# A change to a kernel

A Trainium2 kernel in Tile for eight cores. Each change is traced through the code before it is run; then its result is given, and at the end why.

## The inputs

From the reference program:

~~~python
D_MODEL = 1024
BATCH = 1
SEQ = 1024
DEPTH = 2
GRID_W = 64
CTX_LEN = 256
Q_BLOCK = 128
ROPE_THETA = 10000.0
EPS = 1e-6
N_EVEN = (DEPTH + 1) // 2
N_ODD = DEPTH // 2
A_HEADS = 8
A_Q_LORA = 256
A_KV_LORA = 128
A_NOPE = 64
A_ROPE = 32
A_QK = A_NOPE + A_ROPE
A_V = 64
A_WIDTH = A_HEADS * A_V
B_HEADS = 4
B_D = 64
B_V = 2 * B_D
B_WIDTH = B_HEADS * B_V
E_SIZES = (A_Q_LORA, A_KV_LORA, A_ROPE, A_WIDTH,
           2 * B_HEADS * B_D, 2 * B_HEADS * B_D, B_WIDTH, B_WIDTH)
E_IN = sum(E_SIZES)
E_MIX = A_WIDTH + B_WIDTH
C_HEADS = 8
C_KV_HEADS = 2
C_HD = 128
C_WIDTH = C_HEADS * C_HD
O_SIZES = (C_WIDTH, C_KV_HEADS * C_HD, C_KV_HEADS * C_HD, C_WIDTH)
O_IN = sum(O_SIZES)
kernel_name = 'hybrid_mla_diff_gqa_prefix_trunk'
_drawn_inputs = setup_float32
def setup_float32(seed: int = 0) -> dict:
    key = jax.random.key(0)
    ks = iter(jax.random.split(key, 40))
    def nrm(shape, scale):
        return jax.random.normal(next(ks), shape, jnp.float32) * scale
    def gain(shape):
        return 1.0 + nrm(shape, 0.05)
    D = D_MODEL
    NE, NO = N_EVEN, N_ODD
    inputs = {}
    inputs['x'] = nrm((BATCH, SEQ, D), 1.0)
    inputs['c'] = nrm((BATCH, D), 1.0)
    inputs['ctx'] = nrm((BATCH, CTX_LEN, D), 1.0)
    inputs['c_ctx'] = nrm((D,), 1.0)
    inputs['e_norm_g'] = gain((NE, D))
    inputs['e_w_mod'] = nrm((NE, D, 3 * D), 0.5 * D ** -0.5)
    inputs['e_b_mod'] = nrm((NE, 3 * D), 0.02)
    inputs['e_w_in'] = nrm((NE, D, E_IN), D ** -0.5)
    inputs['a_g_cq'] = gain((NE, A_Q_LORA))
    inputs['a_w_uq'] = nrm((NE, A_Q_LORA, A_HEADS * A_QK), A_Q_LORA ** -0.5)
    inputs['a_g_ckv'] = gain((NE, A_KV_LORA))
    inputs['a_w_ukv'] = nrm((NE, A_KV_LORA, A_HEADS * (A_NOPE + A_V)), A_KV_LORA ** -0.5)
    inputs['a_g_qn'] = gain((NE, A_QK))
    inputs['a_g_kn'] = gain((NE, A_QK))
    inputs['b_g_qn'] = gain((NE, B_D))
    inputs['b_g_kn'] = gain((NE, B_D))
    inputs['b_lam_q1'] = nrm((NE, B_D), 0.1)
    inputs['b_lam_k1'] = nrm((NE, B_D), 0.1)
    inputs['b_lam_q2'] = nrm((NE, B_D), 0.1)
    inputs['b_lam_k2'] = nrm((NE, B_D), 0.1)
    inputs['b_g_out'] = gain((NE, B_V))
    inputs['e_w_out'] = nrm((NE, E_MIX, D), E_MIX ** -0.5)
    inputs['o_norm_g'] = gain((NO, D))
    inputs['o_w_mod'] = nrm((NO, D, 3 * D), 0.5 * D ** -0.5)
    inputs['o_b_mod'] = nrm((NO, 3 * D), 0.02)
    inputs['o_w_in'] = nrm((NO, D, O_IN), D ** -0.5)
    inputs['c_g_qn'] = gain((NO, C_HD))
    inputs['c_g_kn'] = gain((NO, C_HD))
    inputs['o_w_out'] = nrm((NO, C_WIDTH, D), C_WIDTH ** -0.5)
    return inputs
def setup_float32(seed=0):
    import zlib
    import numpy as np
    out = dict(_drawn_inputs(seed))
    spreads = {}
    factors = {'ctx': 4.675,
     'e_norm_g': 8.0,
     'e_b_mod': 4.424,
     'a_g_cq': 8.0,
     'a_w_uq': 5.027,
     'a_g_ckv': 8.0,
     'a_g_qn': 8.0,
     'a_g_kn': 8.0,
     'b_g_qn': 8.0,
     'b_g_kn': 8.0,
     'b_lam_q1': 8.0,
     'b_lam_q2': 8.0,
     'b_lam_k2': 8.0,
     'b_g_out': 8.0,
     'o_norm_g': 8.0,
     'o_b_mod': 8.0,
     'c_g_qn': 8.0,
     'c_g_kn': 8.0}
    for name, (base, spread) in spreads.items():
        noise = np.random.default_rng([zlib.crc32(name.encode()), seed]).standard_normal(out[name].shape)
        drawn = base * np.exp(spread * noise) if base else spread * noise
        out[name] = __import__('jax').numpy.asarray(drawn.astype(out[name].dtype))
    for name, factor in factors.items():
        out[name] = (out[name] * factor).astype(out[name].dtype)
    return out
def setup_inputs():
    return {k: jnp.asarray(v).astype(jnp.bfloat16) for k, v in setup_float32(0).items()}
~~~

## The kernel

This version passes the check below. Parts that the changes do not touch are left out, as marked.

~~~python
import math
from contextlib import ExitStack
import numpy as np
from concourse import bass, masks, mybir
F = mybir.dt.float32
FR = mybir.dt.float32r
H = mybir.dt.float16
BF = mybir.dt.bfloat16
ACT = mybir.ActivationFunctionType
OP = mybir.AluOpType
AX = mybir.AxisListType
RG = [list(range(8))]
EPS = 1e-6
GRID_W = 64
LAM_INIT = 0.8 - 0.6 * math.exp(-0.3 * 0)
# ... lines 16 to 30 left out
def _slot_tables(dim):
    half = dim // 2
# ... lines 33 to 35 left out
def kernel(tc, ins, outs):
    nc = tc.nc
    out = outs[0]
    v, a, g, te, sy = nc.vector, nc.scalar, nc.gpsimd, nc.tensor, nc.sync
# ... lines 40 to 42 left out
    tabC = nc.inline_tensor(
        np.concatenate([np.cos(angC), np.sin(angC)], -1).astype(np.float32), name="rope_c"
    )
# ... lines 46 to 52 stand in the diff
            "smrow": "ROB", "wuq": "qTA2", "wukv": "kTA2", "csA": "OA", "RVC": "ROA",
# ... lines 54 to 60 stand in the diff
            "wmod0": 40960, "ln0": 40960, "ln128": 42496, "ct32": 44032, "sqs": 45952,
        }
        def T(shape, dt, name, pool=sp, tag=None):
            key = tag or name
            if key in OFFS:
                return ar.tile(shape, dt, name=name, tag=name, offset=OFFS[key])
            return pool.tile(shape, dt, name=name, tag=TAGS.get(key, key))
        PSP = {}
        PSP["S"] = stack.enter_context(tc.psum_pool(name="Sp", bufs=2, reuse_waits="tile"))
        PSP["T"] = stack.enter_context(tc.psum_pool(name="Tp", bufs=4, reuse_waits="tile"))
        def S_tile():
            return PSP["S"].tile([128, 1024], F, name="S", tag="S")
        def T_tile(dt=F):
            return PSP["T"].tile([128, 512 if dt is F else 1024], dt, name="T", tag="T")
        def after(later, earlier):
            tc.add_manual_dep(
                later.ins,
                earlier.ins.name,
                mybir.DependencyInfo(mybir.DependencyClass.Sync, mybir.DependencyReason.DATA),
                reason="keep the DMA queues free for the exchange",
            )
# ... lines 82 to 91 stand in the diff
        vec_rows(vec, 8, "c_ctx", 8)
        sy.dma_start(out=wmod[0][:], in_=ins["e_w_mod"][0].rearrange("(k p) c -> p k c", p=128))
        sy.dma_start(out=bmod[:, 0:384], in_=ins["e_b_mod"][:, :])
        xl = T([128, 1024], BF, "xl")
        xc = T([32, 1024], BF, "xc")
        sy.dma_start(out=xl[:], in_=ins["x"][0])
        sy.dma_start(out=xc[:], in_=ins["ctx"][0])
        win = T([128, 8, 1952], BF, "win")
# ... lines 100 to 109 stand in the diff
        csA = T([128, 2, 10, 16], F, "csA")
        csB = T([128, 2, 10, 32], F, "csB")
        csC = T([128, 2, 64], F, "csC")
        SM = {}
        off = 0
        for key, n in (
            ("b_g_qn", 64),
# ... lines 117 to 121 left out
            ("a_g_qn", 96),
            ("a_g_kn", 96),
            ("b_g_out", 128),
            ("c_g_qn", 128),
            ("c_g_kn", 128),
        ):
            SM[key] = (off, n)
# ... lines 129 to 135 stand in the diff
                (csB[:].rearrange("p a b c -> p (a b c)"), tabB[:, :]),
                (csA[:].rearrange("p a b c -> p (a b c)"), tabA[:, :]),
                (win[:, :, 0:416], winsrc[:, :, 0:416]),
                (win[:, :, 1440:1952], winsrc[:, :, 1952:2464]),
# ... lines 140 to 149 stand in the diff
        idb = T([128, 128], BF, "idb")
        idh = T([128, 128], H, "idh")
        v.tensor_copy(idb[:], idf[:])
        v.tensor_copy(idh[:], idf[:])
        ones = T([128, 128], FR, "ones")
        ones_f = T([128, 128], F, "ones_f")
        v.memset(ones_f[:], 1.0)
        v.tensor_copy(ones[:], ones_f[:])
        onesb = T([1, 128], BF, "onesb")
# ... lines 159 to 168 left out
        def silu_parts(dst, src, tmp):
            a.activation(tmp, src, ACT.Exp, scale=-1.0)
            v.tensor_scalar(tmp, tmp, 1e18, 1.0, OP.min, OP.add)
            a.activation(tmp, tmp, ACT.Ln)
            a.activation(tmp, tmp, ACT.Exp, scale=-1.0)
            v.tensor_tensor(dst, src, tmp, OP.mult)
# ... lines 175 to 189 left out
        mall = [T([128, 24, 2], F, f"mall{l}") for l in range(2)]
        def modulation(l):
            mps = T_tile()
            for t in range(3):
                o = mps[:, t * 4 : t * 4 + 4]
                for k in range(8):
                    te.matmul(o, wmod[l][:, k, t * 128 : (t + 1) * 128], sT[:, :, :, k], start=(k == 0), stop=False)
                te.matmul(o, bmod[:, l * 384 + t * 128 : l * 384 + (t + 1) * 128], sel[:], start=False, stop=True)
            m4 = T([128, 3, 2, 2], F, f"m4_{l}")
            v.tensor_copy(m4[:].rearrange("p a b c -> p (a b c)"), mps[:, 0:12])
            ml = T([128, 3, 2], F, f"ml{l}")
            v.tensor_tensor(ml[:], m4[:, :, 0, :], m4[:, :, 1, :], OP.add)
            with tc.collective(replica_groups=RG, shared_outs=[mall[l][:]], sems=1) as cc:
                inc = cc.remote_dma_broadcast_einops(
                    mall[l][:].rearrange("p (r t) w -> p r (t w)", r=8),
                    ml[:].rearrange("p t w -> p (t w)"),
                    remote_sem=cc.sems[0],
                    repeat="R p f -> S p R f",
                )
                cc.wait_inc(cc.sems[0], inc, acquire=[mall[l][:]])
            return cc.triggers[-1]
        am = [T([128, 8, 2], F, f"am{l}") for l in range(2)]
        def scale_shift(l):
            gn = gT[:, 8 * l : 8 * l + 8].unsqueeze(2).broadcast_to([128, 8, 2])
            v.scalar_tensor_tensor(am[l][:], mall[l][:, 8:16, :], 1.0, gn, OP.add, OP.mult)
# ... lines 215 to 228 stand in the diff
        hf = T([128, 8, 160], F, "hf")
        hhi = T([128, 8, 160], H, "hhi")
        hlo = T([128, 8, 160], H, "hlo")
        KG = ((0, 3), (3, 3), (6, 2))
        xpss = []
        for k0, n in KG:
            xps = T_tile()
# ... lines 236 to 297 stand in the diff
                for k in range(8):
                    lhs = hp[:, k, 0:128] if lat else hp[:, k, 128:160]
                    te.matmul(
                        ps, lhs, w(k), start=(k == 0 and i == 0), stop=(k == 7 and i == len(parts) - 1),
                        tile_position=tp,
                    )
        def W(c0, c1):
            return lambda k: win[:, k, c0:c1]
        XB = T([128, 8, 128], F, "XB")
        XA = T([128, 8, 192], F, "XA")
        XV = T([128, 8, 194], H, "XV")
        xb = T([32, 8, 128], F, "xb")
        xa = T([32, 8, 192], F, "xa")
        xv_ = T([32, 8, 194], H, "xv_")
        for t_ in (XV, xv_):
            v.memset(t_[:, :, 64:65], 1.0)
            v.memset(t_[:, :, 193:194], 1.0)
        RA = T([128, 10, 192], F, "RA")
        RV = T([128, 10, 194], H, "RV")
        def to_heads(lat, cx, dst):
            with tc.collective(replica_groups=RG, shared_outs=[dst[:]], sems=1) as cc:
                i1 = cc.remote_dma_broadcast_einops(
                    dst[:, 2:10, :], lat[:], remote_sem=cc.sems[0], rearrange="R p S f -> S p R f"
                )
                i2 = cc.remote_dma_broadcast_einops(
                    dst[:, 0:2, :],
                    cx[:],
                    remote_sem=cc.sems[0],
                    rearrange="R (t p) S f -> S (R p) t f", sizes={"t": 2},
                )
                cc.wait_inc(cc.sems[0], i1 + i2, acquire=[dst[:]])
            return cc.triggers[-1]
# ... lines 330 to 337 stand in the diff
            for k in range(8):
                for j in (1, 2, 0, 3):
                    c0, c1, pr = chunks[j]
                    if i and not pr:
                        continue
                    te.matmul(
                        c0c[32 * j : 32 * j + 32, 0 : c1 - c0], (hhi, hlo)[i][:, k, 128:160], win[:, k, c0:c1],
                        start=(k == 0 and i == 0), stop=(k == 7 and (i == 1 or not pr)),
                        tile_position=(0, 32 * j),
# ... lines 347 to 349 left out
        RB = T([128, 10, 128], F, "RB")
# ... lines 351 to 354 left out
        chi = T([128, 3, 160], H, "chi")
        clo = T([128, 3, 160], H, "clo")
        sqs = T([128, 256], F, "sqs")
        gc = gT[:, 16:19]
        def latents(ps, p, t0, kr):
            st = T([128, 2], F, f"lst{t0}")
# ... lines 361 to 382 left out
        def sum_squares(R, d, name):
            src = R[:].rearrange("p s (w d) -> p (s w) d", d=d)
            sq = T([128, 20, d], F, "sq" + name, tag="sqh")
            sq_ = a.activation(sq[:], src, ACT.Square)
            ss = T([128, 20], F, "ss" + name)
            return sq, ss, sq_
        def sum_reduce(sq, ss):
            return v.reduce_sum(out=ss[:], in_=sq[:], axis=AX.X)
        def inv_rms(ss, d, name):
            rs = T([128, 20], F, "rs" + name)
            rsqrt_mean(rs[:], ss[:], d)
            return rs[:].rearrange("p (s w) -> p s w", w=2)
        def rope(eng, src, C, Sn, half, tmp, dst):
            eng.tensor_tensor(tmp[:, :, 0:half], src[:, :, half : 2 * half], Sn[:, :, 0:half], OP.mult)
            eng.tensor_tensor(tmp[:, :, half:], src[:, :, 0:half], Sn[:, :, half:], OP.mult)
            eng.tensor_tensor(src, src, C, OP.mult)
            eng.tensor_tensor(dst, src, tmp, OP.add)
        ncopy = [0]
        def transposed(src, dst, ident, dt):
            per = 4 if dt is F else 8
            for s0 in range(0, 10, per):
                n = min(per, 10 - s0)
                tp = T_tile(dt)
                for s in range(n):
                    te.transpose(tp[:, s * 128 : (s + 1) * 128], src[:, s0 + s, :], ident[:])
                ncopy[0] += 1
# ... lines 409 to 414 stand in the diff
        sum_reduce(sqB, ssB)
        latents(c0l, 128, 0, XA)
        rsB = inv_rms(ssB, 64, "B")
        for i in range(2):
            (a.copy if i == 0 else v.tensor_copy)(
                XV[:, i:8:2, 65:193], clv[:].rearrange("p (s d) -> p s d", s=4)
            )
# ... lines 422 to 431 stand in the diff
        uc = T_tile()
        ups = [
            (ul[:, 0:384], lambda k: wuq[:, k, 0:384], (0, 1), 0, 384),
# ... lines 435 to 438 left out
        for ps, w, ks, j, n in ups:
# ... lines 440 to 442 left out
        for i in range(4):
            for ps, w, ks, j, n in ups:
                seq = [(k, cp) for k in ks for cp in (chi, clo)]
                if i < len(seq):
                    k, cp = seq[i]
                    te.matmul(
                        uc[32 * j : 32 * j + 32, 0:n], cp[:, k, 128:160], w(k),
                        start=(i == 0), stop=(i == len(seq) - 1), tile_position=(0, 32 * j),
                    )
        for j in range(2):
            hs = slice(4 * j, 4 * j + 4)
            kvl = (ul1[:], ul2[:])[j].rearrange("p (s d) -> p s d", s=4)
# ... lines 455 to 465 stand in the diff
        kTB = T([128, 1280], FR, "kTB")
        for j in range(2):
            hs = slice(4 * j, 4 * j + 4)
            kvl = (ul1[:], ul2[:])[j].rearrange("p (s d) -> p s d", s=4)
# ... lines 470 to 483 stand in the diff
            def qk(o, s_, c0, n):
                te.matmul(o, qT[0:d, s_ * 128 : (s_ + 1) * 128], kT[0:d, c0 : c0 + n], start=True, stop=True)
            if nk == 10:
                for i, s_ in enumerate(slots):
                    S = S_tile()
# ... lines 489 to 525 stand in the diff
                m = min(per, len(slots) - i0)
                O = T_tile()
                Ov = O[:, 0 : m * (width + 1)].rearrange("p (s d) -> p s d", s=m)
                for i in range(m):
                    for k in range(nk):
                        te.matmul(
# ... lines 532 to 542 stand in the diff
        roa = T([32, 8, 64], H, "roa")
        def to_tokens(src, lat, cx):
            with tc.collective(replica_groups=RG, shared_outs=[lat[:], cx[:]], sems=1) as cc:
                i1 = cc.remote_dma_broadcast_einops(
                    lat[:], src[:, 2:10, :], remote_sem=cc.sems[0], rearrange="R p S f -> S p R f"
                )
                i2 = cc.remote_dma_broadcast_einops(
                    cx[:],
                    src[:, 0:2, :],
                    remote_sem=cc.sems[0],
# ... lines 553 to 653 stand in the diff
            ob = T([128, 4, 128], F, f"ob{t0}")
            o2 = rb_[:].rearrange("p (h i) d -> p h i d", i=2)
            v.scalar_tensor_tensor(ob[0:p], o2[:, :, 1, :], nlam[0:p, :], o2[:, :, 0, :], OP.mult, OP.add)
            sq = T([128, 4, 128], F, f"obq{t0}")
            a.activation(sq[0:p], ob[0:p], ACT.Square)
            ss = T([128, 4], F, f"obs{t0}")
# ... lines 660 to 687 left out
        sy.dma_start(out=wout1[:], in_=ins["o_w_out"][0].rearrange("(k p) c -> p k c", p=128))
# ... lines 689 to 696 left out
        h1 = T([128, 8, 160], H, "h1")
        for k in range(8):
            v.tensor_tensor(xn1[:, k, :], x1T[:, k, :], rs1[:], OP.mult)
            for w, t0, t1 in REG:
# ... lines 701 to 705 left out
                else:
                    a.activation(
                        h1[:, k, t0:t1], xn1[:, k, t0:t1], ACT.Identity,
                        scale=am1[:, k, w : w + 1], bias=mall[1][:, k, w : w + 1],
# ... lines 710 to 721 left out
        VL = T([128, 2, 129], H, "VL")
        VC = T([32, 2, 129], H, "VC")
# ... lines 724 to 740 left out
        kf = T([128, 2, 128], H, "kf")
        kc = T([64, 128], H, "kc")
# ... lines 743 to 756 left out
        kTl = T([128, 2, 160], H, "kTl")
# ... lines 758 to 763 left out
        RK = T([128, 8, 2, 160], H, "RK")
        RVL = T([128, 8, 2, 129], H, "RVL")
        RVC = T([128, 2, 2, 129], H, "RVC")
        with tc.collective(replica_groups=RG, shared_outs=[RK[:], RVL[:], RVC[:]], sems=2) as cc:
            i1 = cc.remote_dma_broadcast_einops(
                RK[:].rearrange("p r h t -> p r (h t)"), kTl[:].rearrange("p h t -> p (h t)"),
                remote_sem=cc.sems[0], repeat="R p f -> S p R f",
            )
            i2 = cc.remote_dma_broadcast_einops(
                RVL[:].rearrange("p r h d -> p r (h d)"), VL[:].rearrange("p h d -> p (h d)"), remote_sem=cc.sems[1], repeat="R p f -> S p R f",
            )
            i3 = cc.remote_dma_broadcast_einops(
                RVC[:].rearrange("p t h d -> p t (h d)"), VC[:].rearrange("p h d -> p (h d)"), remote_sem=cc.sems[1], repeat="R (t p) f -> S (R p) t f", sizes={"t": 2},
            )
            cc.wait_inc(cc.sems[0], i1, acquire=[RK[:]])
            cc.wait_inc(cc.sems[1], i2 + i3, acquire=[RVL[:], RVC[:]])
# ... lines 780 to 792 left out
        v.reduce_sum(out=qst[:], in_=q1s[:], axis=AX.X)
# ... lines 794 to 892 left out
        with tc.collective(replica_groups=RG, shared_outs=[allr[:]], sems=1) as cc:
            inc = cc.remote_dma_broadcast_einops(allr[:], res[:], remote_sem=cc.sems[0], repeat="R p f -> S p R f")
            cc.wait_inc(cc.sems[0], inc, acquire=[allr[:]])
        sy.dma_start(out=out[0].rearrange("(r p) d -> p r d", p=128), in_=allr[:])
~~~

## The check

Each version is built for the chip and then run in the instruction-level simulator with its race detector on. The run must end, and the outputs must be finite and agree with the reference within bounds. A version can fail by a data race, a semaphore race, a deadlock, NaN or inf, wrong values, a read of memory that it has not written, or a refusal by the build. The simulator fills memory that was never written with NaN and refuses most reads of bytes that still belong to an earlier tile. Tile gives a tile its slot at its first write; tiles of one tag take their slots in the order in which the code first writes them, while other ready work may be reordered; a deadlock over slots is found when the kernel is built.

## Change 1, to the kernel above

~~~diff
--- before.py
+++ after.py
@@ -46,7 +46,7 @@
     pid = nc.sync.partition_id()
     with tc.sbuf_pool(name="main", bufs=1) as sp, tc.sbuf_pool(name="arena", bufs=1) as ar, tc.sbuf_pool(name="rot", bufs=2) as rot, ExitStack() as stack:
         TAGS = {
-            "ones_f": "SC", "kTl": "roa", "VC": "chi", "kf": "clo", "hf": "Qc", "sqT": "kTA", "xn": "qTA", "yT": "hhi", "h1": "hlo", "RK": "qTB", "RVL": "kTB",
+            "ones_f": "SC", "dh128": "kc", "dl128": "GN", "dh32": "CC", "dl32": "SC", "gout": "VL", "kTl": "roa", "VC": "chi", "kf": "clo", "hf": "Qc", "sqT": "kTA", "xn": "qTA", "yT": "hhi", "h1": "hlo", "RK": "qTB", "RVL": "kTB",
             "x1T": "CB", "rf": "SB", "csB": "OB", "lamt": "VL", "kcq": "csC", "q1": "RA", "q1s": "RB", "q1f": "rnd", "qT1": "XV", "G1": "GL",
             "ob0": "rnd", "obq0": "Kc", "obq128": "Qc", "ob128": "CA", "y0": "xl", "y128": "xc", "y1": "xl",
             "y1T": "xc", "x1t": "Qc", "gbc": "Kc", "kn": "xv_", "kt_": "SA", "ksq": "ROB", "res": "rob",
@@ -54,7 +54,7 @@
         }
         OFFS = {
             "wgate": 0, "win1g": 32768, "wmod1": 0, "wout1": 0,
-            "xsl": 16384, "xsc": 20480, "xsq": 24576,
+            "xsq": 24576, "gtc": 22528,
             "XA": 16384, "xa": 22528, "gt": 28672, "Q2": 16384, "K2": 18944, "rndk": 21504, "wout": 16384,
             "XB": 32768, "xb": 36864, "sqh": 32768, "gt1": 16384,
             "PT0": 6144, "PT1": 49152, "P_0": 49152, "P_1": 51712, "Pt_0": 54272, "Pt_1": 56832,
@@ -82,10 +82,10 @@
         a.preload_act_table_set("natural_log_exp_and_others")
         vec = T([16, 128], BF, "vec")
         vecg = T([19, 128], BF, "vecg")
-        def vec_rows(dst, row, key, n):
+        def vec_rows(dst, row, key, n, eng=sy):
             src = ins[key]
             src = src[0, :] if len(src.shape) == 2 else src[:]
-            sy.dma_start(out=dst[row : row + n, :], in_=src.rearrange("(k p) -> k p", p=128))
+            eng.dma_start(out=dst[row : row + n, :], in_=src.rearrange("(k p) -> k p", p=128))
         wmod = [T([128, 8, 384], BF, "wmod0"), None]
         bmod = T([1, 768], BF, "bmod")
         vec_rows(vec, 0, "c", 8)
@@ -100,10 +100,10 @@
         wgate = T([128, 8, 1024], BF, "wgate")
         winsrc = ins["e_w_in"][0].rearrange("(k p) c -> p k c", p=128)
         sy.dma_start(out=win[:, :, 416:928], in_=winsrc[:, :, 928:1440])
-        vec_rows(vecg, 0, "e_norm_g", 8)
-        vec_rows(vecg, 8, "o_norm_g", 8)
-        vec_rows(vecg, 16, "a_g_cq", 2)
-        vec_rows(vecg, 18, "a_g_ckv", 1)
+        vec_rows(vecg, 0, "e_norm_g", 8, g)
+        vec_rows(vecg, 8, "o_norm_g", 8, g)
+        vec_rows(vecg, 16, "a_g_cq", 2, g)
+        vec_rows(vecg, 18, "a_g_ckv", 1, g)
         sy.dma_start(out=bmod[:, 384:768], in_=ins["o_b_mod"][:, :])
         wuq = T([128, 2, 768], BF, "wuq")
         wukv = T([128, 1024], BF, "wukv")
@@ -129,7 +129,7 @@
             off += n
         smrow = T([1, off], BF, "smrow")
         for key, (o, n) in SM.items():
-            sy.dma_start(out=smrow[:, o : o + n], in_=ins[key][:, :])
+            g.dma_start(out=smrow[:, o : o + n], in_=ins[key][:, :])
         def rest_of_loads(gate):
             for o_, i_ in (
                 (win[:, :, 928:1440], winsrc[:, :, 1440:1952]),
@@ -140,10 +140,10 @@
                 (wuq[:], ins["a_w_uq"][0].rearrange("(k p) c -> p k c", p=128)),
                 (wukv[:], ins["a_w_ukv"][0]),
                 (csC[:].rearrange("p a b -> p (a b)"), tabC[bass.ds(pid * 128, 128), :]),
-                (wgate[:, :, 0:512], winsrc[:, :, 416:928]),
             ):
                 after(sy.dma_start(out=o_, in_=i_), gate)
         def gate_loads(gate):
+            after(sy.dma_start(out=wgate[:, :, 0:512], in_=winsrc[:, :, 416:928]), gate)
             after(sy.dma_start(out=wgate[:, :, 512:1024], in_=winsrc[:, :, 2464:2976]), gate)
         idf = T([128, 128], F, "idf")
         masks.make_identity(nc, idf[:])
@@ -215,14 +215,17 @@
             return am[l]
         rest_of_loads(modulation(0))
         REG = ((0, 0, 128), (1, 128, 160))
-        xsl = T([128, 1024], F, "xsl")
-        xsc = T([32, 1024], F, "xsc")
         xsq = T([128, 1024], F, "xsq")
-        for src, dst, p in ((xl, xsl, 128), (xc, xsc, 32)):
+        diags = []
+        for src, p in ((xl, 128), (xc, 32)):
             xst = T([128, 1], F, f"xst{p}")
             a.activation(xsq[0:p], src[:], ACT.Square, accum_out=xst[0:p, :])
             rsqrt_mean(xst[0:p, :], xst[0:p, :], 1024)
-            v.tensor_scalar(dst[:], src[:], xst[0:p, :], None, OP.mult)
+            dh = T([128, 128], H, f"dh{p}")
+            dl = T([128, 128], H, f"dl{p}")
+            v.tensor_scalar(dh[0:p, 0:p], idf[0:p, 0:p], xst[0:p, :], None, OP.mult)
+            v.scalar_tensor_tensor(dl[0:p, 0:p], idf[0:p, 0:p], xst[0:p, :], dh[0:p, 0:p], OP.mult, OP.subtract)
+            diags.append((dh, dl))
         gps = T_tile(BF)
         te.transpose(gps[:, 0:19], vecg[:], idb[0:19, 0:19])
         v.tensor_copy(gT[:], gps[:, 0:19])
@@ -236,62 +239,28 @@
             xpss.append(xps)
             for k in range(k0, k0 + n):
                 c = (k - k0) * 160
-                te.transpose(xps[:, c : c + 128], xsl[:, k * 128 : (k + 1) * 128], idf[:])
-                te.transpose(xps[:, c + 128 : c + 160], xsc[:, k * 128 : (k + 1) * 128], idf[0:32, 0:32])
+                for src, (dh, dl), p, t0 in ((xl, diags[0], 128, 0), (xc, diags[1], 32, 128)):
+                    for i, dg_ in enumerate((dh, dl)):
+                        te.matmul(
+                            xps[:, c + t0 : c + t0 + p], src[:, k * 128 : (k + 1) * 128], dg_[0:p, 0:p],
+                            start=(i == 0), stop=(i == 1),
+                        )
         am0 = scale_shift(0)
-        def bc(t_, k0, n, m):
-            return t_[:, k0 : k0 + n, 0:1].broadcast_to([128, n, m])
+        def bc(t_, w, k0, n, m):
+            return t_[:, k0 : k0 + n, w : w + 1].broadcast_to([128, n, m])
         for (k0, n), xps in zip(KG, xpss):
             ks = slice(k0, k0 + n)
             xv = xps[:, 0 : n * 160].rearrange("p (k t) -> p k t", k=n)
-            v.tensor_tensor(hf[:, ks, 0:128], xv[:, :, 0:128], bc(am0, k0, n, 128), OP.mult)
-            v.tensor_tensor(hf[:, ks, 0:128], hf[:, ks, 0:128], bc(mall[0], k0, n, 128), OP.add)
-            for k in range(k0, k0 + n):
-                a.activation(
-                    hf[:, k, 128:160], xv[:, k - k0, 128:160], ACT.Identity,
-                    scale=am0[:, k, 1:2], bias=mall[0][:, k, 1:2],
-                )
+            for w, t0, t1 in REG:
+                v.tensor_tensor(hf[:, ks, t0:t1], xv[:, :, t0:t1], bc(am0, w, k0, n, t1 - t0), OP.mult)
+            for w, t0, t1 in REG:
+                v.tensor_tensor(hf[:, ks, t0:t1], hf[:, ks, t0:t1], bc(mall[0], w, k0, n, t1 - t0), OP.add)
             a.copy(hhi[:, ks, :], hf[:, ks, :])
-            (g if k0 == 3 else v).tensor_tensor(hlo[:, ks, :], hf[:, ks, :], hhi[:, ks, :], OP.subtract)
-        smps = S_tile()
-        for o in range(0, off, 512):
-            n = min(512, off - o)
-            te.matmul(smps[:, o : o + n], onesb[:], smrow[:, o : o + n], start=True, stop=True)
+            g.tensor_tensor(hlo[:, ks, :], hf[:, ks, :], hhi[:, ks, :], OP.subtract)
         sm = T([128, off], F, "sm")
-        a.copy(sm[:], smps[:, 0:off])
         def SV(key, lo=0, hi=None):
             o, n = SM[key]
             return sm[:, o + lo : o + (n if hi is None else hi)]
-        lamt = T([128, 2, 64], F, "lamt")
-        lamd = T([128, 4], F, "lamd")
-        v.tensor_tensor(lamt[:, 0, :], SV("b_lam_q1"), SV("b_lam_k1"), OP.mult)
-        v.tensor_tensor(lamt[:, 1, :], SV("b_lam_q2"), SV("b_lam_k2"), OP.mult)
-        v.reduce_sum(out=lamd[:, 0:2], in_=lamt[:], axis=AX.X)
-        a.activation(lamd[:, 0:2], lamd[:, 0:2], ACT.Exp)
-        nlam = T([128, 1], F, "nlam")
-        v.tensor_tensor(nlam[:], lamd[:, 1:2], lamd[:, 0:1], OP.subtract)
-        v.tensor_scalar(nlam[:], nlam[:], -LAM_INIT, None, OP.add)
-        def rope_tables(name, cs, nslot, half, keys, lo):
-            n = len(keys)
-            C = T([128, nslot, n, 2 * half], F, "C" + name)
-            Sn = T([128, nslot, n, 2 * half], F, "S" + name)
-            for i, (key, sc) in enumerate(keys):
-                for hf_ in range(2):
-                    own = SV(key, lo + hf_ * half, lo + (hf_ + 1) * half).unsqueeze(1).broadcast_to([128, nslot, half])
-                    oth = SV(key, lo + (1 - hf_) * half, lo + (2 - hf_) * half)
-                    oth = oth.unsqueeze(1).broadcast_to([128, nslot, half])
-                    d = slice(hf_ * half, (hf_ + 1) * half)
-                    v.scalar_tensor_tensor(C[:, :, i, d], cs[0], sc, own, OP.mult, OP.mult)
-                    v.scalar_tensor_tensor(Sn[:, :, i, d], cs[1], -sc if hf_ == 0 else sc, oth, OP.mult, OP.mult)
-            return C, Sn
-        CB, SB = rope_tables(
-            "B", (csB[:, 0], csB[:, 1]), 10, 32, (("b_g_qn", 64**-0.5), ("b_g_kn", 1.0)), 0
-        )
-        CA, SA = rope_tables(
-            "A", (csA[:, 0], csA[:, 1]), 10, 16, (("a_g_qn", 96**-0.5), ("a_g_kn", 1.0)), 64
-        )
-        GN = T([128, 64], F, "GN")
-        v.scalar_tensor_tensor(GN[:], SV("a_g_qn", 0, 64), 96**-0.5, SV("a_g_kn", 0, 64), OP.mult, OP.mult)
         def proj(ps, w, precise, lat=True, tp=None):
             parts = (hhi, hlo) if precise else (hhi,)
             for i, hp in enumerate(parts):
@@ -330,8 +299,46 @@
         cl = S_tile()
         for j in range(2):
             proj(cl[:, j * 512 : (j + 1) * 512], W(416 + 512 * j, 928 + 512 * j), True)
-        a.copy(XB[:, :, 0:64], cl[:, 0:512].rearrange("p (s d) -> p s d", s=8))
+            if j == 0:
+                a.copy(XB[:, :, 0:64], cl[:, 0:512].rearrange("p (s d) -> p s d", s=8))
+                smps = S_tile()
+                for o in range(0, off, 512):
+                    n = min(512, off - o)
+                    te.matmul(smps[:, o : o + n], onesb[:], smrow[:, o : o + n], start=True, stop=True)
+                a.copy(sm[:], smps[:, 0:off])
         v.tensor_copy(XB[:, :, 64:128], cl[:, 512:1024].rearrange("p (s d) -> p s d", s=8))
+        lamt = T([128, 2, 64], F, "lamt")
+        lamd = T([128, 4], F, "lamd")
+        v.tensor_tensor(lamt[:, 0, :], SV("b_lam_q1"), SV("b_lam_k1"), OP.mult)
+        v.tensor_tensor(lamt[:, 1, :], SV("b_lam_q2"), SV("b_lam_k2"), OP.mult)
+        v.reduce_sum(out=lamd[:, 0:2], in_=lamt[:], axis=AX.X)
+        a.activation(lamd[:, 0:2], lamd[:, 0:2], ACT.Exp)
+        nlam = T([128, 1], F, "nlam")
+        v.tensor_tensor(nlam[:], lamd[:, 1:2], lamd[:, 0:1], OP.subtract)
+        v.tensor_scalar(nlam[:], nlam[:], -LAM_INIT, None, OP.add)
+        def rope_tables(name, cs, nslot, half, keys, lo):
+            n = len(keys)
+            C = T([128, nslot, n, 2 * half], F, "C" + name)
+            Sn = T([128, nslot, n, 2 * half], F, "S" + name)
+            for i, (key, sc) in enumerate(keys):
+                for hf_ in range(2):
+                    own = SV(key, lo + hf_ * half, lo + (hf_ + 1) * half).unsqueeze(1).broadcast_to([128, nslot, half])
+                    oth = SV(key, lo + (1 - hf_) * half, lo + (2 - hf_) * half)
+                    oth = oth.unsqueeze(1).broadcast_to([128, nslot, half])
+                    d = slice(hf_ * half, (hf_ + 1) * half)
+                    v.scalar_tensor_tensor(C[:, :, i, d], cs[0], sc, own, OP.mult, OP.mult)
+                    v.scalar_tensor_tensor(Sn[:, :, i, d], cs[1], -sc if hf_ == 0 else sc, oth, OP.mult, OP.mult)
+            return C, Sn
+        gout = T([128, 128], F, "gout")
+        v.tensor_scalar(gout[:], SV("b_g_out"), 1.0 - LAM_INIT, None, OP.mult)
+        CB, SB = rope_tables(
+            "B", (csB[:, 0], csB[:, 1]), 10, 32, (("b_g_qn", 64**-0.5), ("b_g_kn", 1.0)), 0
+        )
+        CA, SA = rope_tables(
+            "A", (csA[:, 0], csA[:, 1]), 10, 16, (("a_g_qn", 96**-0.5), ("a_g_kn", 1.0)), 64
+        )
+        GN = T([128, 64], F, "GN")
+        v.scalar_tensor_tensor(GN[:], SV("a_g_qn", 0, 64), 96**-0.5, SV("a_g_kn", 0, 64), OP.mult, OP.mult)
         c0c = T_tile()
         chunks = ((0, 416, True), (416, 928, True), (928, 1440, True), (1440, 1952, False))
         for i in range(2):
@@ -409,6 +416,7 @@
                 (a.copy if ncopy[0] % 2 else v.tensor_copy)(
                     dst[:, s0 * 128 : (s0 + n) * 128], tp[:, 0 : n * 128]
                 )
+                yield
         rnd = T([128, 10, 96], FR, "rnd")
         rndf = rnd[:].bitcast(F)
         sqB, ssB, _ = sum_squares(RB, 64, "B")
@@ -422,10 +430,15 @@
         QB = T([128, 10, 128], F, "QB", tag="Qc")
         KB = T([128, 10, 128], F, "KB", tag="Kc")
         tmpB = T([128, 10, 2, 64], F, "tmpB", tag="sqh")
-        for i, (eng, dst) in enumerate(((v, QB), (g, KB))):
+        v.tensor_tensor(
+            RB[:].rearrange("p s (w d) -> p s w d", w=2), RB[:].rearrange("p s (w d) -> p s w d", w=2),
+            rsB.unsqueeze(3).broadcast_to([128, 10, 2, 64]), OP.mult,
+        )
+        for i, (eng, dst) in ((1, (g, KB)), (0, (v, QB))):
             src = RB[:, :, 64 * i : 64 * i + 64]
-            eng.tensor_tensor(src, src, rsB[:, :, i : i + 1].broadcast_to([128, 10, 64]), OP.mult)
             rope(eng, src, CB[:, :, i, :], SB[:, :, i, :], 32, tmpB[:, :, i, :], dst[:, :, 0:64])
+        v.tensor_copy(rnd[:, :, 0:64], QB[:, :, 0:64])
+        v.tensor_tensor(QB[:, :, 64:128], QB[:, :, 0:64], rndf[:, :, 0:64], OP.subtract)
         ul = S_tile()
         ul1 = T_tile()
         ul2 = T_tile()
@@ -455,11 +468,9 @@
             kvc = uc[64 + 32 * j : 96 + 32 * j, :].rearrange("p (s d) -> p s d", s=4)
             a.copy(XA[:, hs, 0:96], ul[:, 512 * j : 512 * j + 384].rearrange("p (s d) -> p s d", s=4))
             a.copy(XA[:, hs, 96:160], kvl[:, :, 0:64])
-            a.copy(xa[:, hs, 0:96], uc[32 * j : 32 * j + 32, 0:384].rearrange("p (s d) -> p s d", s=4))
+            v.tensor_copy(xa[:, hs, 0:96], uc[32 * j : 32 * j + 32, 0:384].rearrange("p (s d) -> p s d", s=4))
             v.tensor_copy(xa[:, hs, 96:160], kvc[:, :, 0:64])
         to_heads(XA, xa, RA)
-        v.tensor_copy(rnd[:, :, 0:64], QB[:, :, 0:64])
-        v.tensor_tensor(QB[:, :, 64:128], QB[:, :, 0:64], rndf[:, :, 0:64], OP.subtract)
         a.copy(KB[:, :, 65:128], KB[:, :, 1:64])
         g.memset(KB[:, :, 64:65], 1.0)
         qTB = T([128, 1280], FR, "qTB")
@@ -470,14 +481,17 @@
             kvc = uc[64 + 32 * j : 96 + 32 * j, :].rearrange("p (s d) -> p s d", s=4)
             a.copy(XV[:, hs, 0:64], kvl[:, :, 64:128])
             v.tensor_copy(xv_[:, hs, 0:64], kvc[:, :, 64:128])
-        to_heads(XV, xv_, RV)
-        transposed(QB, qTB, idf, F)
-        transposed(KB, kTB, idf, F)
-        startup.close()
+        rv_sent = to_heads(XV, xv_, RV)
+        for _ in transposed(QB, qTB, idf, F):
+            pass
+        for _ in transposed(KB, kTB, idf, F):
+            pass
         OB = T([128, 10, 128], H, "OB")
         OA = T([128, 10, 64], H, "OA")
         nb = [0]
-        def row_max(qT, kT, d, slots, nk):
+        BATCHES = ((range(0, 2), 2), (range(2, 6), 10), (range(6, 10), 10))
+        def row_max(qT, kT, d, b):
+            slots, nk = BATCHES[b]
             ns = len(slots)
             nmx = T([128, 4], BF, "nmx", rot)
             nmp = T([128, 2, 4], F, "nmp", rot)
@@ -489,37 +503,27 @@
                     for j in range(2):
                         qk(S[:, j * 512 : (j + 1) * 512], s_, 256 + j * 512, 512)
                     v.reduce_max(out=nmp[:, 0, i : i + 1], in_=S[:], axis=AX.X, negate=True)
+                    yield
             S = S_tile()
             for i, s_ in enumerate(slots):
                 qk(S[:, i * 256 : (i + 1) * 256], s_, 0, 256)
-            last = v.reduce_max(
+            v.reduce_max(
                 out=nmp[:, 1, 0:ns], in_=S[:, 0 : ns * 256].rearrange("p (s k) -> p s k", s=ns), axis=AX.X, negate=True
             )
             if nk == 10:
                 v.tensor_tensor(nmx[:, 0:ns], nmp[:, 0, 0:ns], nmp[:, 1, 0:ns], OP.min)
             else:
                 v.tensor_copy(nmx[:, 0:ns], nmp[:, 1, 0:ns])
+            yield
             mr = T_tile()
-            for i in range(len(slots)):
+            for i in range(ns):
                 te.matmul(
                     mr[d : d + 1, i * 128 : (i + 1) * 128], nmx[:, i : i + 1], idb[:], start=True, stop=True,
                     tile_position=(0, d),
                 )
-            n = len(slots) * 128
-            return last, a.copy(qT[d : d + 1, slots[0] * 128 : slots[0] * 128 + n], mr[d : d + 1, 0:n])
-        def probs(passes, slots, nk):
-            PT = T([128, 10, 512], H, f"PT{nb[0] % 2}")
-            nb[0] += 1
-            q0, n = slots[0] * 128, len(slots) * 128
-            for k in range(nk):
-                st = T_tile()
-                for i, (qT, kT) in enumerate(passes):
-                    te.matmul(
-                        st[:, 0:n], kT[:, k * 128 : (k + 1) * 128], qT[:, q0 : q0 + n],
-                        start=(i == 0), stop=(i == len(passes) - 1),
-                    )
-                a.activation(PT[:, k, 0:n], st[:, 0:n], ACT.Exp)
-            return PT
+            n = ns * 128
+            a.copy(qT[d : d + 1, slots[0] * 128 : slots[0] * 128 + n], mr[d : d + 1, 0:n])
+            yield
         def values(PT, slots, nk, v0, width, dst):
             per = 2 if width == 128 else 4
             for i0 in range(0, len(slots), per):
@@ -532,11 +536,49 @@
                             Ov[:, i, :], PT[:, k, (i0 + i) * 128 : (i0 + i + 1) * 128], RV[:, k, v0 : v0 + width + 1],
                             start=(k == 0), stop=(k == nk - 1),
                         )
+                        yield
                 rz = T([128, 4], F, "rz4", rot)
                 v.reciprocal(rz[:, 0:m], Ov[:, :, width])
                 for i in range(m):
                     a.activation(dst[:, slots[0] + i0 + i, :], Ov[:, i, 0:width], ACT.Copy, scale=rz[:, i : i + 1])
-        BATCHES = ((range(0, 2), 2), (range(2, 6), 10), (range(6, 10), 10))
+                yield
+        def take(gen, n=10**6):
+            for _ in range(n):
+                if next(gen, StopIteration) is StopIteration:
+                    return
+        def weave(main, side, ratio):
+            acc = 0.0
+            for _ in main:
+                acc += ratio
+                take(side, int(acc))
+                acc -= int(acc)
+        def chain(*gens):
+            for x_ in gens:
+                for _ in x_:
+                    yield
+        nPT = [0]
+        def soft_values(passes, v0, width, dst):
+            pv = iter(())
+            for slots, nk in BATCHES:
+                PT = T([128, 10, 512], H, f"PT{nPT[0] % 2}")
+                nPT[0] += 1
+                q0, n = slots[0] * 128, len(slots) * 128
+                for k in range(nk):
+                    st = T_tile()
+                    for i, (qT, kT) in enumerate(passes):
+                        te.matmul(
+                            st[:, 0:n], kT[:, k * 128 : (k + 1) * 128], qT[:, q0 : q0 + n],
+                            start=(i == 0), stop=(i == len(passes) - 1),
+                        )
+                    a.activation(PT[:, k, 0:n], st[:, 0:n], ACT.Exp)
+                    if k:
+                        take(pv, 5)
+                    yield
+                take(pv)
+                pv = values(PT, slots, nk, v0, width, dst)
+            while next(pv, StopIteration) is not StopIteration:
+                take(pv, 5)
+                yield
         ROB = T([128, 8, 128], H, "ROB")
         ROA = T([128, 8, 64], H, "ROA")
         rob = T([32, 8, 128], H, "rob")
@@ -553,101 +595,149 @@
                     rearrange="R (S p) t f -> S (t p) R f", sizes={"t": 2},
                 )
                 cc.wait_inc(cc.sems[0], i1 + i2, acquire=[lat[:], cx[:]])
-        def max_pass(qT, kT, d):
-            return [row_max(qT, kT, d, slots, nk) for slots, nk in BATCHES]
-        def soft_values(passes, v0, width, dst):
-            for slots, nk in BATCHES:
-                values(probs(passes, slots, nk), slots, nk, v0, width, dst)
-        lastB, firstB = max_pass(qTB, kTB, 64)[-1]
         GL = T([128, 1024], H, "GL")
         GC = T([32, 1024], H, "GC")
-        gl = S_tile()
-        glc = T_tile()
-        for j in range(2):
-            proj(gl[:, j * 512 : (j + 1) * 512], lambda k: wgate[:, k, j * 512 : (j + 1) * 512], False)
-        for k in range(8):
+        xT = T([128, 8, 160], BF, "xT")
+        def silu_steps(dst, src, tmp):
+            a.copy(dst, src)
+            a.activation(tmp, src, ACT.Exp, scale=-1.0)
+            g.tensor_scalar(tmp, tmp, 1e18, 1.0, OP.min, OP.add)
+            yield
+            a.activation(tmp, tmp, ACT.Ln)
+            a.activation(tmp, tmp, ACT.Exp, scale=-1.0)
+            g.tensor_tensor(dst, dst, tmp, OP.mult)
+            yield
+        def gates():
+            gt = T([128, 1024], F, "gt")
             for j in range(2):
-                te.matmul(
-                    glc[32 * j : 32 * j + 32, :], hhi[:, k, 128:160], wgate[:, k, j * 512 : (j + 1) * 512],
-                    start=(k == 0), stop=(k == 7), tile_position=(0, 32 * j),
-                )
-        gt = T([128, 1024], F, "gt")
-        silu_parts(GL[:], gl[:, 0:1024], gt[:])
-        for j in range(2):
-            silu_parts(
-                GC[:, 512 * j : 512 * j + 512], glc[32 * j : 32 * j + 32, :], gt[0:32, 512 * j : 512 * j + 512]
-            )
-        for G_, p in ((GL, 128), (GC, 32)):
-            gv = G_[:, 512:1024].rearrange("p (h d) -> p h d", h=4)
-            go = SV("b_g_out")[0:p].unsqueeze(1).broadcast_to([p, 4, 128])
-            v.scalar_tensor_tensor(gv, gv, 1.0 - LAM_INIT, go, OP.mult, OP.mult)
-        xT = T([128, 8, 160], BF, "xT")
-        for i in range(2):
-            xps = T_tile(BF)
-            xv = xps[:, 0:640].rearrange("p (k t) -> p k t", k=4)
-            for k in range(4):
-                kk = 4 * i + k
-                te.transpose(xv[:, k, 0:128], xl[:, kk * 128 : (kk + 1) * 128], idb[:])
-                te.transpose(xv[:, k, 128:160], xc[:, kk * 128 : (kk + 1) * 128], idb[0:32, 0:32])
-            a.copy(xT[:, 4 * i : 4 * i + 4, :], xv)
-        with tc.issue_after(firstB.ins):
-            sqA, ssA, _ = sum_squares(RA, 96, "A")
-        with tc.issue_after(lastB.ins):
-            sum_reduce(sqA, ssA)
-        rsA = inv_rms(ssA, 96, "A")
-        QA = T([128, 10, 128], F, "QA", tag="Qc")
-        KA = T([128, 10, 128], F, "KA", tag="Kc")
-        tmpA = T([128, 10, 2, 32], F, "tmpA", tag="sqh")
-        for i, (eng, dst) in enumerate(((v, QA), (g, KA))):
-            src = RA[:, :, 96 * i : 96 * i + 96]
-            eng.tensor_tensor(src, src, rsA[:, :, i : i + 1].broadcast_to([128, 10, 96]), OP.mult)
-            rope(eng, src[:, :, 64:96], CA[:, :, i, :], SA[:, :, i, :], 16, tmpA[:, :, i, :], dst[:, :, 64:96])
-        v.tensor_tensor(QA[:, :, 0:64], RA[:, :, 0:64], GN[:].unsqueeze(1).broadcast_to([128, 10, 64]), OP.mult)
-        a.copy(KA[:, :, 0:64], RA[:, :, 96:160])
-        a.copy(KA[:, :, 97:128], KA[:, :, 65:96])
-        g.memset(KA[:, :, 96:97], 1.0)
-        Q2 = T([128, 10, 128], BF, "Q2")
-        K2 = T([128, 10, 128], BF, "K2")
-        v.tensor_copy(rnd[:], QA[:, :, 0:96])
-        v.tensor_tensor(QA[:, :, 96:128], QA[:, :, 64:96], rndf[:, :, 64:96], OP.subtract)
+                gl = T_tile()
+                for k in range(8):
+                    te.matmul(
+                        gl[:], hhi[:, k, 0:128], wgate[:, k, j * 512 : (j + 1) * 512], start=(k == 0), stop=(k == 7)
+                    )
+                    if k % 4 == 3:
+                        yield
+                js = slice(j * 512, (j + 1) * 512)
+                yield from silu_steps(GL[:, js], gl[:], gt[:, js])
+            gv = GL[:, 512:1024].rearrange("p (h d) -> p h d", h=4)
+            g.tensor_tensor(gv, gv, gout[:].unsqueeze(1).broadcast_to([128, 4, 128]), OP.mult)
+            glc = T_tile()
+            for k in range(8):
+                for j in range(2):
+                    te.matmul(
+                        glc[32 * j : 32 * j + 32, :], hhi[:, k, 128:160], wgate[:, k, j * 512 : (j + 1) * 512],
+                        start=(k == 0), stop=(k == 7), tile_position=(0, 32 * j),
+                    )
+                if k % 4 == 3:
+                    yield
+            gtc = T([64, 512], F, "gtc")
+            a.activation(gtc[:], glc[0:64, :], ACT.Exp, scale=-1.0)
+            g.tensor_scalar(gtc[:], gtc[:], 1e18, 1.0, OP.min, OP.add)
+            yield
+            a.activation(gtc[:], gtc[:], ACT.Ln)
+            a.activation(gtc[:], gtc[:], ACT.Exp, scale=-1.0)
+            for j in range(2):
+                v.tensor_tensor(
+                    GC[:, 512 * j : 512 * j + 512], glc[32 * j : 32 * j + 32, :], gtc[32 * j : 32 * j + 32, :], OP.mult
+                )
+            gv = GC[:, 512:1024].rearrange("p (h d) -> p h d", h=4)
+            g.tensor_tensor(gv, gv, gout[0:32].unsqueeze(1).broadcast_to([32, 4, 128]), OP.mult)
+            yield
+            for i in range(2):
+                xps = T_tile(BF)
+                xv = xps[:, 0:640].rearrange("p (k t) -> p k t", k=4)
+                for k in range(4):
+                    kk = 4 * i + k
+                    te.transpose(xv[:, k, 0:128], xl[:, kk * 128 : (kk + 1) * 128], idb[:])
+                    te.transpose(xv[:, k, 128:160], xc[:, kk * 128 : (kk + 1) * 128], idb[0:32, 0:32])
+                a.copy(xT[:, 4 * i : 4 * i + 4, :], xv)
+                yield
+        wmod[1] = T([128, 8, 384], BF, "wmod1")
+        w1src = ins["o_w_in"][0].rearrange("(k p) c -> p k c", p=128)
+        wout = T([128, 8, 1024], BF, "wout")
+        win1 = T([128, 8, 1952], BF, "win1", tag="win")
+        win1g = T([128, 8, 1024], BF, "win1g")
+        def load(gate, *pairs):
+            for o_, i_ in pairs:
+                after(sy.dma_start(out=o_, in_=i_), gate)
+        def win1_load(gate, c0, c1):
+            load(gate, (win1[:, :, c0:c1], w1src[:, :, c0:c1]))
         qTA = T([128, 1280], FR, "qTA")
         kTA = T([128, 1280], FR, "kTA")
         qTA2 = T([128, 1280], BF, "qTA2")
         kTA2 = T([128, 1280], BF, "kTA2")
-        transposed(QA, qTA, idf, F)
-        transposed(KA, kTA, idf, F)
-        v.tensor_tensor(Q2[:, :, 0:64], QA[:, :, 0:64], rndf[:, :, 0:64], OP.subtract)
-        a.copy(Q2[:, :, 64:128], QA[:, :, 0:64])
-        rndk = T([128, 10, 64], FR, "rndk")
-        v.tensor_copy(rndk[:], KA[:, :, 0:64])
-        g.tensor_tensor(K2[:, :, 64:128], KA[:, :, 0:64], rndk[:].bitcast(F), OP.subtract)
-        a.copy(K2[:, :, 0:64], KA[:, :, 0:64])
-        transposed(Q2, qTA2, idb, BF)
-        transposed(K2, kTA2, idb, BF)
-        max_pass(qTA, kTA, 96)
-        soft_values([(qTB, kTB)], 65, 128, OB)
+        def prologue_a():
+            sqA, ssA, _ = sum_squares(RA, 96, "A")
+            yield
+            sum_reduce(sqA, ssA)
+            rsA = inv_rms(ssA, 96, "A")
+            yield
+            QA = T([128, 10, 128], F, "QA", tag="Qc")
+            KA = T([128, 10, 128], F, "KA", tag="Kc")
+            Q2 = T([128, 10, 128], BF, "Q2")
+            K2 = T([128, 10, 128], BF, "K2")
+            rndk = T([128, 10, 64], FR, "rndk")
+            tmpA = T([128, 10, 2, 32], F, "tmpA", tag="sqh")
+            q, k = RA[:, :, 0:96], RA[:, :, 96:192]
+            v.tensor_tensor(q, q, rsA[:, :, 0:1].broadcast_to([128, 10, 96]), OP.mult)
+            v.tensor_tensor(k, k, rsA[:, :, 1:2].broadcast_to([128, 10, 96]), OP.mult)
+            yield
+            g.memset(KA[:, :, 96:97], 1.0)
+            g.tensor_copy(KA[:, :, 0:64], k[:, :, 0:64])
+            rope(g, k[:, :, 64:96], CA[:, :, 1, :], SA[:, :, 1, :], 16, tmpA[:, :, 1, :], KA[:, :, 64:96])
+            g.tensor_copy(KA[:, :, 97:128], KA[:, :, 65:96])
+            g.tensor_copy(K2[:, :, 0:64], k[:, :, 0:64])
+            rope(v, q[:, :, 64:96], CA[:, :, 0, :], SA[:, :, 0, :], 16, tmpA[:, :, 0, :], QA[:, :, 64:96])
+            v.tensor_tensor(QA[:, :, 0:64], q[:, :, 0:64], GN[:].unsqueeze(1).broadcast_to([128, 10, 64]), OP.mult)
+            yield
+            v.tensor_copy(rnd[:], QA[:, :, 0:96])
+            v.tensor_tensor(QA[:, :, 96:128], QA[:, :, 64:96], rndf[:, :, 64:96], OP.subtract)
+            yield
+            yield from transposed(QA, qTA, idf, F)
+            v.tensor_tensor(Q2[:, :, 0:64], QA[:, :, 0:64], rndf[:, :, 0:64], OP.subtract)
+            g.tensor_copy(Q2[:, :, 64:128], QA[:, :, 0:64])
+            yield
+            yield from transposed(KA, kTA, idf, F)
+            v.tensor_copy(rndk[:], k[:, :, 0:64])
+            v.tensor_tensor(K2[:, :, 64:128], k[:, :, 0:64], rndk[:].bitcast(F), OP.subtract)
+            yield
+            yield from transposed(Q2, qTA2, idb, BF)
+            yield from transposed(K2, kTA2, idb, BF)
+        def max_b(b):
+            return row_max(qTB, kTB, 64, b)
+        def max_a(b):
+            return row_max(qTA, kTA, 96, b)
+        gt_ = gates()
+        soft_b = soft_values([(qTB, kTB)], 65, 128, OB)
+        soft_a = soft_values([(qTA, kTA), (qTA2, kTA2)], 0, 64, OA)
+        win1_load(rv_sent, 1024, 1536)
+        win1_load(rv_sent, 0, 512)
+        win1_load(rv_sent, 512, 1024)
+        weave(chain(max_b(0), max_b(1)), gt_, 1.6)
+        pa = prologue_a()
+        take(pa, 1)
+        weave(max_b(2), gt_, 0.7)
+        weave(pa, chain(gt_, soft_b), 1.2)
+        take(gt_)
+        load(
+            rv_sent,
+            (wmod[1][:], ins["o_w_mod"][0].rearrange("(k p) c -> p k c", p=128)),
+            (win1g[:, :, 0:512], w1src[:, :, 1536:2048]),
+            (win1g[:, :, 512:1024], w1src[:, :, 2048:2560]),
+            (wout[:], ins["e_w_out"][0].rearrange("(k p) c -> p k c", p=128)),
+        )
+        weave(chain(max_a(0), max_a(1)), soft_b, 2.0)
+        take(soft_b)
         to_tokens(OB, ROB, rob)
-        soft_values([(qTA, kTA), (qTA2, kTA2)], 0, 64, OA)
+        weave(max_a(2), soft_a, 2.0)
+        modulation(1)
+        take(soft_a)
         to_tokens(OA, ROA, roa)
+        am1 = scale_shift(1)
         CC, SC = rope_tables(
             "C", (csC[:, 0:1], csC[:, 1:2]), 1, 64, (("c_g_qn", 128**-0.5), ("c_g_kn", 1.0)), 0
         )
-        wmod[1] = T([128, 8, 384], BF, "wmod1")
-        w1src = ins["o_w_in"][0].rearrange("(k p) c -> p k c", p=128)
-        wout = T([128, 8, 1024], BF, "wout")
-        win1 = T([128, 8, 1952], BF, "win1", tag="win")
-        for o_, i_ in (
-            (wmod[1][:], ins["o_w_mod"][0].rearrange("(k p) c -> p k c", p=128)),
-            (win1[:, :, 1024:1536], w1src[:, :, 1024:1536]),
-            (win1[:, :, 0:512], w1src[:, :, 0:512]),
-            (win1[:, :, 512:1024], w1src[:, :, 512:1024]),
-            (wout[:], ins["e_w_out"][0].rearrange("(k p) c -> p k c", p=128)),
-        ):
-            after(sy.dma_start(out=o_, in_=i_), firstB)
-        win1g = T([128, 8, 1024], BF, "win1g")
-        after(sy.dma_start(out=win1g[:], in_=w1src[:, :, 1536:2560]), firstB)
-        modulation(1)
-        am1 = scale_shift(1)
+        startup.close()
         yT = T([128, 8, 160], H, "yT")
         for p, rb_, ra_, G_, t0 in ((128, ROB, ROA, GL, 0), (32, rob, roa, GC, 128)):
             y = T([128, 1024], H, f"y{t0}")
~~~

### Trace

1. The hunks in diff order.
 - TAGS: `dh128`→`kc`, `dl128`→`GN`, `dh32`→`CC`, `dl32`→`SC`, `gout`→`VL`.
 - OFFS: `xsl` and `xsc` go, and `gtc` comes in at 22528.
 - `vecg` and `smrow` loads move to the `g` queue. The first half of `wgate` moves into `gate_loads`.
 - Normalisation plus transpose becomes two matmuls with fp16 diagonals into `xps`. The context columns of `hf` move to `v`, and `hlo` to `g`.
 - `smps` and the copy into `sm` move after the first half of `cl`, the lambda and the rope tables after both halves; `gout` is new.
 - `transposed`, `row_max` and `values` become generators. The RB scaling and `rnd` are reordered.
 - Gates, A prologue, softmax and maxima are woven; weight loads, `modulation(1)` and `startup.close()` move.

2. Diagonals. Is `te.matmul(xps[...], src[:, k*128:...], dg_[0:p, 0:p])` legal and right? The contraction runs over p tokens and the output is [128 features, p tokens]. The bf16 stationary with fp16 moving operand has 2-byte dtypes on both sides, like `hp` fp16 against `win` bf16 in `proj`. Three chunks of 160 give 480 fp32 columns, inside one bank. The region for k=0 is 0:128 and then 128:160; the last is 448:480. Each pair is start, then accumulate, before the next region's start. The Trainium skill says `first_mm` clears the bits of the whole bank but not the data, so finished regions survive. `dl` holds the fp16 remainder: for the context the scale is about 0.21 and the remainder at most about 6e-5, with subnormal steps of 6e-8. Relative error is about 3e-7, and off-diagonals are exactly zero. This closes.

3. The tags of step 1, each with one slot. `SC` runs `ones_f`, `dl32`, then the C table. The printed reader of `ones_f` is the copy into `ones`, which precedes `dl32`. `CC` runs `dh32`, then the late table. `GN` runs `dl128`, then GN, written after the `xps` matmuls. `kc` runs `dh128`, then layer 1. `VL` runs `lamt` (read by `reduce_sum` before `gout` is written), `gout` (last read in `gates`), then VL. Sizes are 256 to 516 bytes, so there is no growth that matters. No printed old tile is read after its successor's first write.

4. `hf`: `bc(am0, w, k0, n, m)` picks column w of [128,8,2], and `bc(mall[0], w, ...)` takes rows 0:8 of 24, the shift that `mall[..][:, k, w]` gave before. `g` reads only `hf` and `hhi`, both SBUF. It closes at `REG = ((0, 0, 128), (1, 128, 160))`.

5. `smps` between the halves of `cl`. Two S slots of two banks each hold `cl` and `smps`. `a.copy(XB[:, :, 0:64], cl[:, 0:512]...)` reads bank 0 of the slot while j=1 writes bank 1. `off` is 6·64 + 2·96 + 3·128 = 960, pieces 512 and 448, and the read is 0:960. `sm` is written before the first `SV`. `smrow` has all 960 columns loaded, and `ROB` is written much later. Closed.

6. RB scaling: `rsB.unsqueeze(3)` is [128,10,2,1], matching the `p s w d` view. `QB` and `KB` write separate tiles, with separate `tmpB` slices. `rnd[:, :, 0:64]` is written before `rndf` is read, and `QB` columns 64:128 exist before the transposes. The two transposed generators are drained by `for _ in`. Closed.

7. Weave counts. `gates` yields 4 for each j, then 2, 1, 1 and 2: 14 in all. `max_b(0)` yields 2 and `max_b(1)` yields 6, so 8 steps at 1.6 make 12 gate steps; `gtc` has then been written and read. `max_b(2)` gives 6 at 0.7, total 4.2, which finishes the gates. `soft_b` therefore starts after all of `max_b`, through `chain(gt_, soft_b)`.

8. Arena overlaps. `gtc` is 22528–24576 and `rndk` 21504–24064. Do both live at once? `rndk` is first written late in `prologue_a`, by `v.tensor_copy(rndk[:], k...)`, after the gates end. `xa` (22528–28672) is sent before `gates` begins. `gt` is 28672–32768, clear of Q2, K2 and `rndk`. `wgate` (0–16384) is last read by `glc`, before PT0 (6144–16384) and before `wmod1` (0–6144). `wout` (16384–32768) and `win1g` (32768–49152) are loaded after `pa` is exhausted, so Q2, K2, `rndk` and `tmpA` are finished. A slot cycle does not appear.

9. `soft_a` against `max_a(2)`. That maximum yields 4+1+1 = 6, at ratio 2.0 making 12 side steps. `soft_a` has 2 yields for batch 0 and 10 for batch 1, so step 12 is the last of batch 1. Batch 2 needs row 96 of `qTA` for slots 6–9; `a.copy(qT[d : d + 1, ...])` is traced in step 6 of the maximum, ahead of `take(soft_a)`. Closed exactly at the boundary.

10. PT rotation. `soft_b` takes PT0, PT1, PT0 and `soft_a` takes PT1, PT0, PT1. `take(pv)` drains the previous batch's values before the next `pv`, so PT0 is rewritten after batch 0's values are traced. T tiles: once the gates are done, at most one O, one `st` and one `mr` or `tp` are live, against four slots. During `modulation(1)` it is O and `mps`. Each interleaved accumulation has its own bank.

11. Prologue A. `k[:, :, 0:64]` is scaled and never changed by `rope`, which touches 64:96, so K2 and `rndk` see what KA holds. KA's column 96 is 1.0 and 97:128 copies 65:96 after rope. Q2's low part uses `rndf` after `v.tensor_copy(rnd[:], QA[:, :, 0:96])`. All transposes of QA precede `max_a`, which replaces row 96.

12. Gates. `g.tensor_scalar` and `g.tensor_tensor` act on `gt`, `gtc`, GL, GC and `gout`, all SBUF. The Trainium skill bars GpSimd from PSUM, and `a.copy(dst, src)` takes `gl` out first. `gtc[0:64]` reads only rows that `glc` wrote. The GC product has one PSUM and one SBUF input, both starting at 32j, so the quadrant rule for two SBUF inputs does not apply. Rounding the gate to fp16 before the product adds about 2^-11. `gout` carries `1.0 - LAM_INIT`.

13. Moved loads. `rv_sent` is `cc.triggers[-1]`, the same kind of object as the gate of `rest_of_loads`. `win1` reuses `win`, whose printed reads lie before the sends. `wmod[1]` is assigned before `modulation(1)`, and `scale_shift(1)` follows it. The definition of `startup` and the call of `gate_loads` are in lines left out, so nothing is concluded from them.

14. Weighing. No printed access lacks a writer or an ordering. The riskiest new access is `soft_a` reading row 96 of `qTA` for the last batch, closed by the 12-step count and the copy before the last `yield`. Next is `gtc` against `rndk`, closed by the gates ending before `pa` resumes. The forecast is a pass, with the residue in the unseen lines.

Verdict before the run: it passes the check (chance of passing: 77 in 100).

### Result

The version passed the check.

## Why change 1 passed

A near version was refused by the build:

~~~text
ValueError: Not enough space for pool "rot" with 1.3125 kb per partition, max_allocated=0 in MemoryType.SB. There was 0.6875 kb per partition left
Pool allocated at kernel.py:61
~~~

From that version to this one:

~~~diff
--- before.py
+++ after.py
@@ -47,5 +47,5 @@
     with tc.sbuf_pool(name="main", bufs=1) as sp, tc.sbuf_pool(name="arena", bufs=1) as ar, tc.sbuf_pool(name="rot", bufs=2) as rot, ExitStack() as stack:
         TAGS = {
-            "ones_f": "SC", "dh128": "kf", "dl128": "kc2", "dh32": "VL", "dl32": "dl32", "kTl": "roa", "VC": "chi", "kf": "clo", "hf": "Qc", "sqT": "kTA", "xn": "qTA", "yT": "hhi", "h1": "hlo", "RK": "qTB", "RVL": "kTB",
+            "ones_f": "SC", "dh128": "kc", "dl128": "GN", "dh32": "CC", "dl32": "SC", "gout": "VL", "kTl": "roa", "VC": "chi", "kf": "clo", "hf": "Qc", "sqT": "kTA", "xn": "qTA", "yT": "hhi", "h1": "hlo", "RK": "qTB", "RVL": "kTB",
             "x1T": "CB", "rf": "SB", "csB": "OB", "lamt": "VL", "kcq": "csC", "q1": "RA", "q1s": "RB", "q1f": "rnd", "qT1": "XV", "G1": "GL",
             "ob0": "rnd", "obq0": "Kc", "obq128": "Qc", "ob128": "CA", "y0": "xl", "y128": "xc", "y1": "xl",
@@ -555,5 +555,6 @@
         def chain(*gens):
             for x_ in gens:
-                yield from x_
+                for _ in x_:
+                    yield
         nPT = [0]
         def soft_values(passes, v0, width, dst):
~~~

Space is the tightest point. `T` uses `tag=TAGS.get(key, key)`, so a tag name that no other tile uses gets a slot of its own. In the near version `dh128` went to tag `kf`, but `kf` itself maps to `clo`; `dl128` went to `kc2`, and `dl32` kept its own name. No other printed tile uses these three tags, so that is three new slots of 256 bytes. `gout`, without a printed entry there, likely took another 512. The message leaves 0.6875 kb for a pool of 1.3125 kb: 640 bytes short. The new entries `kc`, `GN`, `CC`, `SC` and `VL` are existing tags with slots of 256, 256, 1024, 1024 and 516 bytes, so likely 1280 bytes come back. Deciding rule: same tag, same slots, from the code and the message.

The second hunk guards something the refusal hid. `weave(pa, chain(gt_, soft_b), 1.2)` drops its chain after 16 steps of `pa`, when `soft_b` has made 19 of its first 22. Under `yield from x_`, closing the dropped chain closes `soft_b` too, and `take(soft_b)` would emit nothing: slots 4 to 9 of `OB` unwritten (not run). `for _ in x_:` leaves `soft_b` alive.

On a chip. No chip run of this version is shown, and a pass in the simulator leaves that open.

The trace in hindsight. The forecast was right. Step 3 decided most: it shows the shared tags' lifetimes, but not that fresh names would overflow. False in step 3: "Sizes are 256 to 516 bytes"; the C tables it lists in `CC` and `SC` are 2·128·4 = 1024 bytes. False in step 10: "During `modulation(1)` it is O and `mps`"; after 12 steps of `soft_a`, batch 0's five value yields are spent and batch 1's O is not begun, so only `mps` remains of the two. Also false there: "Each interleaved accumulation has its own bank"; the two interleaved groups of `glc` share one bank and are kept apart only by their quadrants. Step 7 named `chain(gt_, soft_b)` without asking what its disposal does to `soft_b`; the pass settles that, along with space. Step 5 (the total 960) leans on left-out lines, and step 13 leaves `startup` open because its definition is left out.

To carry over. When small tiles are added to a nearly full SBUF, check that each tag they are given is one another tile really uses after the mapping. When a half-used Python generator is wrapped to weave instructions, check that dropping the wrapper does not close it.
